# A change to a kernel

A Trainium2 kernel in raw Bass. Each change is traced through the code before it is run; then its result is given, and at the end why.

## The inputs

From the reference program:

~~~python
D_MODEL = 1024
BATCH = 1
SEQ = 256
DEPTH = 1
SB_WIDTH = D_MODEL // 2
SB_HEAD_DIM = 64
SB_HEADS = SB_WIDTH // SB_HEAD_DIM
SB_BLOCK = 128
HGRN_WIDTH = D_MODEL // 2
HGRN_HEAD_DIM = 128
HGRN_HEADS = HGRN_WIDTH // HGRN_HEAD_DIM
HGRN_CHUNK = 64
N_EXPERTS = 32
TOP_K = 4
D_FF = D_MODEL
SWIGLU_ALPHA = 1.702
SWIGLU_LIMIT = 7.0
EXPERT_BLOCK = 128
DEEPNORM_ALPHA = (2 * DEPTH) ** 0.25
DEEPNORM_BETA = (8 * DEPTH) ** -0.25
LN_EPS = 1e-5
RMS_EPS = 1e-6
IN_SPLITS = (SB_WIDTH, SB_WIDTH, SB_WIDTH, HGRN_WIDTH, HGRN_WIDTH, HGRN_WIDTH, HGRN_WIDTH, D_MODEL, D_MODEL)
IN_WIDTH = sum(IN_SPLITS)
D_CONV = D_MODEL
CONV_A_WIDTH = 3
EXPAND = 2
D_INNER = EXPAND * D_MODEL
HEAD_DIM = 64
N_HEADS = D_INNER // HEAD_DIM
N_GROUPS = 4
D_STATE = 128
SSD_CONV_WIDTH = 4
CHUNK = 128
D_XBC = D_INNER + 2 * N_GROUPS * D_STATE
D_FF_2 = 2816
FFN_CONV_WIDTH = 3
N_IN = 2 * D_MODEL + 3 * D_CONV + D_INNER + D_XBC + N_HEADS
EPS = 1e-5
DT_MIN = 1e-3
DT_MAX = 1e-1
def setup_inputs(seed=0):
    out = dict(first_inputs(seed))
    for name, value in second_inputs(seed + 1).items():
        if name != "x":
            out[name + "_2"] = value
    return out
def setup_inputs(seed=0):
    import zlib
    import numpy as np
    out = dict(_drawn_inputs(seed))
    spreads = {}
    factors = {'hgrn_lb_logits': 8.0,
     'hgrn_norm_g': 4.742,
     'router_b': 4.801,
     'expert_b_up': 8.0,
     'expert_b_down': 8.0,
     'ssd_conv_b_2': 4.252,
     'd_skip_2': 8.0,
     'ssd_norm_w_2': 5.812,
     'norm_ffn_w_2': 4.445,
     'ffn_conv_b_2': 6.36,
     'final_norm_w_2': 2.781}
    for name, (base, spread) in spreads.items():
        noise = np.random.default_rng([zlib.crc32(name.encode()), seed]).standard_normal(out[name].shape)
        drawn = base * np.exp(spread * noise) if base else spread * noise
        out[name] = __import__('jax').numpy.asarray(drawn.astype(out[name].dtype))
    for name, factor in factors.items():
        out[name] = (out[name] * factor).astype(out[name].dtype)
    return out
~~~

## The kernel

This version passes the check below. Parts that the changes do not touch are left out, as marked.

~~~python
from collections import namedtuple
from contextlib import ExitStack
import numpy as np
import concourse.bass as bass
from concourse import mybir
from concourse.alu_op_type import AluOpType as ALU
FP32 = mybir.dt.float32
F32R = mybir.dt.float32r
INT32 = mybir.dt.int32
ACT = mybir.ActivationFunctionType
LOG_EXP = "natural_log_exp_and_others"
AX = mybir.AxisListType
P = 128
T = 256
TT = T // P
D = 1024
KD = D // P
COLS = 256
# ... lines 19 to 58 left out
        self.eng, self.sem, self.n = eng, sem, 0
# ... lines 60 to 63 left out
    def wait(self, n=None):
# ... lines 65 to 70 left out
        self.lo_done = sem(f"{name}_lo_done")
        self.gemm_done = sem(f"{name}_gemm_done")
# ... lines 73 to 87 left out
    def w(self, s, kt, cols):
        return (self.w_hi[:, s, 0:kt * cols].rearrange("p (k n) -> p k n", k=kt),
                self.w_lo[:, s, 0:kt * cols].rearrange("p (k n) -> p k n", k=kt))
# ... lines 91 to 96 left out
        self.hi_done, self.lo_done, self.gemm_done = sem("m1_hi_done"), sem("m1_lo_done"), sem("m1_gemm_done")
# ... lines 98 to 114 left out
    def w(self, n, kt, cols):
        return (self.w_hi[:, n % RING, 0:kt * cols].rearrange("p (k n) -> p k n", k=kt),
                self.low(n)[:, 0:kt * cols].rearrange("p (k n) -> p k n", k=kt))
def product3(pe, out, lhs, rhs, start, stop, shared=False):
    (ah, al), (bh, bl) = lhs, rhs
    pe.matmul(out, lhsT=ah, rhs=bh, start=start, stop=False, skip_group_check=shared)
    pe.matmul(out, lhsT=ah, rhs=bl, start=False, stop=False, skip_group_check=shared)
    return pe.matmul(out, lhsT=al, rhs=bh, start=False, stop=stop, skip_group_check=shared)
def features_out(pe, bank, w, x, j, kt, first=True, last=True, wait_k=None):
    shared = not (first and last)
    for t in range(2):
        for k in range(kt):
            c = slice((2 * j + t) * P, (2 * j + t + 1) * P)
            if wait_k and t == 0:
                wait_k(k)
            m = product3(pe, bank[:, t * T:(t + 1) * T], (w[0][:, k, c], w[1][:, k, c]),
                         (x[0][:, k, :], x[1][:, k, :]), first and k == 0 and (t == 0 or not shared), last and k == kt - 1, shared)
    return m
# ... lines 133 to 143 left out
class LayerNorm:
# ... lines 145 to 150 left out
    def centre(self, t, sources, centred=None):
        self.dve.wait_ge(self.var_ready, t + 1)
        n = D // len(sources)
        for c, x in enumerate(sources):
            ins = self.dve.scalar_tensor_tensor(out=self.h[:, t, n * c:n * c + n], in0=x, scalar=self.mv[:, t, 0:1],
# ... lines 156 to 160 left out
    def scale(self, t):
# ... lines 162 to 166 left out
    own.add(act.activation(tmp, src, ACT.Ln, scale=scale, bias=bias))
    own.wait()
    act.activation(dst, tmp, ACT.Exp, scale=-0.5).then_inc(signal, 1)
def mixer1(nc, A, s, out_dbg=None):
    with ExitStack() as ctx:
        def sb(name, shape, dt=FP32):
            return ctx.enter_context(nc.sbuf_tensor(name, shape, dt))
        sems = []
        def sem(name):
            sems.append(nc.alloc_semaphore(name))
            return sems[-1]
# ... lines 178 to 202 left out
        def C(name):
            return s.con[:, SHARED.index(name), :] if name in SHARED else con1[:, MIXER1.index(name), :]
# ... lines 205 to 222 left out
        st = FrontStream(s, sem, w_hi, spare, spare_low)
# ... lines 224 to 266 left out
        def split_lo(dve, n):
            if n < N_UNITS:
                st.lo(dve, n)
# ... lines 270 to 343 left out
        def scalar(act):
# ... lines 345 to 438 left out
            act.activation(E, E, ACT.Exp, scale=-0.5).then_inc(rstd_ready, 1)
            split_hi(act, NW + 3)
            act.wait_ge(o_gated, 1)
            for h in range(4):
                act.activation(hg_hi[:, h, :], Q4[:, h, :], ACT.Copy, scale=half_g[:, h:h + 1]).then_inc(hg_hi_done, 1)
# ... lines 444 to 447 left out
            for c in range(4):
                act.wait_ge(hgr_out, c + 1)
                act.activation(pair(x_hi, c), pair(gates, c), ACT.Copy, scale=0.5).then_inc(merged_hi, 1)
# ... lines 451 to 465 left out
        def vector(dve):
# ... lines 467 to 475 left out
            dve.tensor_scalar(alpha_identity[:, :], C("identity"), DEEPNORM_ALPHA, None, op0=ALU.mult).then_inc(alpha_ready, 1)
            for c in range(4):
                dve.wait_ge(tr_hi, c + 1)
                sl = slice(2 * c, 2 * c + 2)
                dve.tensor_tensor(x_lo[:, sl, :].rearrange("p a t -> p (a t)"), s.bank[2 + c][:, :],
                                  x_hi[:, sl, :].rearrange("p a t -> p (a t)").bitcast(FP32), ALU.subtract).then_inc(tr_free, 1)
            for i in range(2):
                dve.wait_ge((first_hi, st.hi_done)[i], 1)
                dve.tensor_tensor(half_unit(st.low(0), i), half_unit(st.raw(0), i), half_unit(w_hi[:, 0, :], i).bitcast(FP32),
                                  ALU.subtract).then_inc((first_lo, st.lo_done)[i], 1)
            for n in range(1, RING):
                split_lo(dve, n)
            diag = lambda name: C(name).unsqueeze(1).unsqueeze(1).to_broadcast([P, 4, 2, P])
            def softplus(g):
                dve.wait_ge(sp_raw, g + 1)
                sync_step(dve.scalar_tensor_tensor(out=spl_flat, in0=z_flat, scalar=0.0, in1=spl_flat, op0=ALU.max, op1=ALU.add))
                dve.tensor_tensor(spl[:, :, 0:3:2, :], spl[:, :, 0:3:2, :], diag("strict_upper"), ALU.mult).then_inc(sp_ready, 1)
# ... lines 493 to 498 left out
            def low(dst, bank, hi, ready, signal):
                dve.wait_ge(ready[0], ready[1])
                dve.tensor_tensor(dst, bank, hi.bitcast(FP32), ALU.subtract).then_inc(signal, 1)
# ... lines 502 to 507 left out
            dve.tensor_copy(s.rows[0:16, 0, :].rearrange("p (a c) -> p a c", a=2),
                            s.dskip[0:16, :].unsqueeze(2).to_broadcast([16, 2, 64])).then_inc(rows_zero, 1)
# ... lines 510 to 521 left out
            dve.tensor_tensor(lb[:, 1, :], l1, lb[:, 4, :], ALU.subtract).then_inc(cols_ready, 1)
# ... lines 523 to 536 left out
            dve.tensor_copy(anti, C("identity")[:, ::-1]).then_inc(anti_ready, 1)
# ... lines 538 to 548 left out
                    step(dve.tensor_tensor_scan(hb[:, h, c], C("ones"), hlf[:, h, c], 0.0, op0=ALU.mult, op1=ALU.add))
# ... lines 550 to 556 left out
            def exponent_args(j):
                if j == 0:
                    last = hb[:, :, P - 1:P].to_broadcast([P, 4, P])
                    dve.tensor_tensor(E4[:, :, 0:P], last, hb[:, :, 0:P], ALU.subtract).then_inc(e_args, 1)
                    dve.tensor_copy(E4[:, :, P:T], hb[:, :, P:T]).then_inc(e_args, 1)
                else:
# ... lines 563 to 565 left out
                    dve.tensor_tensor(e0, ref, b0, ALU.subtract).then_inc(e_args, 1)
                    dve.tensor_tensor(e1, b1, ref, ALU.subtract).then_inc(e_args, 1)
# ... lines 568 to 574 left out
            for j in range(10):
                n = 12 + j
                if j < 8:
# ... lines 578 to 586 left out
                    else:
                        h = HALVES[j - 1]
                        dve.tensor_tensor(Q[:, 0:512].rearrange("p (n h) -> p n h", h=h), halves(q_f, h)[1], halves(E, h)[1], ALU.mult).then_inc(qk_ready, 1)
                        for t in range(TT):
                            c = slice(t * P, (t + 1) * P)
                            dst = k_pairs[:, :, ::-1] if t else k_pairs
                            ins = dve.tensor_tensor(head_halves(dst, h)[0], head_halves(hk[:, :, c], h)[0], head_halves(E4[:, :, c], h)[0], ALU.mult)
                            if t:
                                ins.then_inc(qk_ready, 1)
# ... lines 596 to 621 left out
            def gated_product(c, g):
                b = NW + c
                dve.wait_ge(st.gemm_done, b + 1)
# ... lines 625 to 632 left out
            for h in range(4):
                dve.wait_ge(hg_hi_done, h + 1)
                dve.scalar_tensor_tensor(out=hg_lo[:, h, :], in0=Q4[:, h, :], scalar=half_g[:, h:h + 1],
                                         in1=hg_hi[:, h, :].bitcast(FP32), op0=ALU.mult, op1=ALU.subtract).then_inc(hg_done, 1)
# ... lines 637 to 640 left out
            for c in range(4):
# ... lines 642 to 646 left out
                dve.scalar_tensor_tensor(out=pair(x_lo, c), in0=pair(gates, c), scalar=0.5, in1=pair(x_hi, c).bitcast(FP32),
                                         op0=ALU.mult, op1=ALU.subtract).then_inc(merged_done, 1)
# ... lines 649 to 659 left out
            dve.wait_ge(st.gemm_done, NW + 10)
# ... lines 661 to 683 left out
                step(dve.tensor_tensor_scan(rank, C("ones")[:, 0:N_EXPERTS], eq, 0.0, op0=ALU.mult, op1=ALU.add))
# ... lines 685 to 698 left out
            dve.wait_ge(st.gemm_done, NW + 12)
# ... lines 700 to 734 left out
        def tensor(pe):
# ... lines 736 to 748 left out
            def gemm(n):
                st_w = st.w(n, KD, COLS)
                pe.wait_ge(st.lo_done, n + 1)
# ... lines 752 to 756 left out
                else:
                    wait_bank(pe, n)
                    features_out(pe, s.bank[n % 2], st_w, (x_hi, x_lo), 0, KD).then_inc(st.gemm_done, 1)
# ... lines 760 to 795 left out
            def first_gemm():
                hi, lo = st.w(0, KD, COLS)
                for t in range(TT):
                    c, out = slice(t * P, t * P + P), s.bank[0][:, T * t:T * t + T]
                    for w, x in ((hi, x_hi), (hi, x_lo), (lo, x_hi)):
                        for k in range(KD):
                            if k == 0 and x is x_hi:
                                pe.wait_ge((first_lo, st.lo_done)[t] if w is lo else (first_hi, st.hi_done)[t], 1)
# ... lines 804 to 808 left out
                m.then_inc(st.gemm_done, 1)
# ... lines 810 to 818 left out
            for i in range(3):
                pe.transpose(s.bank[6][:, P * i:P * i + P], s.rows[:, i, :], C("identity")).then_inc(tr_done, 1)
# ... lines 821 to 873 left out
            def branch(u, between=None):
# ... lines 875 to 877 left out
                pe.wait_ge(st.lo_done, n + 1)
                for j in range(2):
                    b = NW + 2 * u + j
                    wait_bank(pe, b)
                    features_out(pe, s.bank[b % 2], w, x, j, 4).then_inc(st.gemm_done, 1)
# ... lines 883 to 916 left out
            for u in range(NO_UNITS):
                n, c, kh = NW + NB_UNITS + u, u // 2, u % 2
                pe.wait_ge(st.lo_done, n + 1)
# ... lines 920 to 958 left out
            pe.matmul(s.bank[3][:, 0:N_EXPERTS], lhsT=C("ones"), rhs=m1, start=False, stop=True).then_inc(pos_mm, 1)
# ... lines 960 to 962 left out
def experts(nc, A, s):
    UNITS = EXPERT_UNITS
    DVE_STEPS = 5 + 2 * 2
    with ExitStack() as ctx:
        def sb(name, shape, dt=FP32):
            return ctx.enter_context(nc.sbuf_tensor(name, shape, dt))
        sems = []
        def sem(name):
            sems.append(nc.alloc_semaphore(name))
            return sems[-1]
# ... lines 973 to 998 left out
        C = lambda name: s.con[:, SHARED.index(name), :]
# ... lines 1000 to 1053 left out
        def act_step(act, i, last=False):
# ... lines 1055 to 1058 left out
            for b in range(2):
                act.wait_ge(glu_ready, i * 2 + b + 1)
                act.activation(tanh[:, b, :, :], pre[:, b, :, 0, :], ACT.Tanh, scale=0.851).then_inc(tanh_ready, 1)
# ... lines 1062 to 1071 left out
            act.activation(y_rows[:, :], U[0][:, :], ACT.Copy, scale=0.5).then_inc(y_out, 1)
# ... lines 1073 to 1090 left out
        def vector_steps(dve, steps):
# ... lines 1092 to 1116 left out
            def step(i, last=False):
# ... lines 1118 to 1120 left out
                for b in range(2):
                    both = pre[:, b, :, :, :]
                    dve.wait_ge(turned, i * 2 + b + 1)
                    dve.tensor_tensor(both.rearrange("p g k n -> p (g k) n").rearrange("p a (h n) -> p a h n", h=2),
                                      TB[b][:, :].rearrange("p (a h n) -> p a h n", a=4, h=2),
                                      bias_now[:, :, 2 * b:2 * b + 2].unsqueeze(3).to_broadcast([P, 4, 2, SLOTS]), ALU.add).then_inc(bank_t_read, 1)
# ... lines 1127 to 1165 left out
        def tensor_steps(pe, first):
# ... lines 1167 to 1211 left out
            def turn(b):
                for gk in range(4):
                    m = pe.transpose(TB[b][:, P * gk:P * gk + P], up_rows[:, b, gk:512:4], C("identity"))
                m.then_inc(turned, 1)
# ... lines 1216 to 1312 left out
def mixer2(nc, A, s):
    XBC_TAPS, A_TAPS, N_HEADS, N_GROUPS = 4, 3, 32, 4
    with ExitStack() as ctx:
        def sb(name, shape, dt=FP32):
            return ctx.enter_context(nc.sbuf_tensor(name, shape, dt))
        sems = []
        def sem(name):
            sems.append(nc.alloc_semaphore(name))
            return sems[-1]
# ... lines 1322 to 1343 left out
        C = lambda name: s.con[:, SHARED.index(name), :]
        diag = rstd
        diag = diag[:, :].rearrange("p (t c) -> p t c", t=TT)
        squares_of_h = zt[:, 4:8, :].rearrange("p a t -> p (a t)")
        st = s.back
        evac_sem = [sem(f"m3_evac{i}") for i in range(4)]
# ... lines 1350 to 1361 left out
        merged, merged_hi, merged_done, out_first, h_done = (sem("m3_" + n) for n in (
            "merged", "merged_hi", "merged_done", "out_first", "h_done"))
        s.h_done = h_done
# ... lines 1365 to 1382 left out
        def split_lo(dve, n):
            st.lo(dve, n // 3, n % 3, KD * COLS)
# ... lines 1385 to 1407 left out
        def gpsimd(pool):
# ... lines 1409 to 1412 left out
            pool.wait_ge(evac_sem[2], 4)
            pool.wait_ge(evac_sem[1], 4)
            pool.wait_ge(evac_sem[0], 4)
# ... lines 1416 to 1422 left out
            for g in range(N_GROUPS):
                y = xbc[:, 4 * g:4 * g + 4, :].rearrange("p a t -> p (a t)")
                pool.wait_ge(y_ready, 4 * g + 4)
                pool.wait_ge(evac_sem[(33 + 2 * g) % 3], use_of[33 + 2 * g] + 1)
                pool.wait_ge(evac_sem[(32 + 2 * g) % 3], use_of[32 + 2 * g] + 1)
# ... lines 1428 to 1433 left out
                pool.tensor_tensor(xbc[:, 4 * g:4 * g + 4, :], xbc[:, 4 * g:4 * g + 4, :],
                                   rstd[:, :].unsqueeze(1).to_broadcast([P, 4, T]), ALU.mult).then_inc(normed, 1)
        def scalar(act):
# ... lines 1437 to 1440 left out
            for t in range(TT):
# ... lines 1442 to 1446 left out
                act.activation(diag[:, t, :], C("identity"), ACT.Copy, scale=mv[:, t, 2:3]).then_inc(diag_ready, 1)
            for k in range(KD):
                act.wait_ge(ut_mm, k // 2 + 1)
                act.activation(u_hi[:, k, :], s.bank[3 + k // 2][:, T * (k % 2):T * (k % 2) + T], ACT.Copy, scale=s.col("norm_mix_w_2", k)).then_inc(ut_hi, 1)
# ... lines 1451 to 1462 left out
            def evac(n, dst, func, scale=1.0, signal=None):
                act.wait_ge(st.gemm_done, n + 1)
                act.activation(dst, s.bank[bank_of[n]][:, :], func, scale=scale).then_inc(signal or evac_sem[bank_of[n]], 1)
# ... lines 1466 to 1471 left out
            for n in range(12, 24):
                m = n - 12
                act.wait_ge(st.gemm_done, n + 1)
                for t in range(2):
                    act.activation(xbc[:, 2 * m + t, :], s.bank[n % 3][:, T * t:T * t + T], ACT.Identity,
                                   scale=s.col("ssd_conv_w_2", 24 * 3 + 2 * m + t), bias=s.col("ssd_conv_b_2", 2 * m + t)).then_inc(tap_done, 1)
                split_hi(act, n + 3)
                act.wait_ge(evac_sem[n % 3], use_of[n] + 1)
# ... lines 1480 to 1482 left out
            def decays(p):
# ... lines 1484 to 1493 left out
                act.activation(both, both, ACT.Exp, scale=-1.0).then_inc(decay_ready, 1)
            def group_squares(g):
                act.wait_ge(gated, g + 1)
                for c in range(2):
                    act.activation(squares[c], pair(xbc, 2 * g + c), ACT.Square, scale=0.5).then_inc(squared, 1)
            def group_rstd(g):
# ... lines 1500 to 1505 left out
                act.activation(rstd[:, :], rstd[:, :], ACT.Exp, scale=-0.5).then_inc(rstd_ready, 1)
            def group_hi(g):
                act.wait_ge(normed, g + 1)
                if g == 2:
                    act.wait_ge(st.gemm_done, 44)
                dst = ya_hi if g < 2 else u_hi
                for i in range(4):
                    act.activation(dst[:, 4 * (g % 2) + i, :], xbc[:, 4 * g + i, :], ACT.Copy,
                                   scale=half_w[:, 4 * g + i:4 * g + i + 1]).then_inc(y_hi, 1)
            for n in range(24, 44):
# ... lines 1516 to 1521 left out
                elif n < 32:
                    act.wait_ge(st.gemm_done, n + 1)
# ... lines 1524 to 1546 left out
            for n in range(45, 55):
                if n < 51:
                    split_hi(act, n + 3)
                if 48 <= n < 52:
                    act.wait_ge(merged, n - 47)
                    act.activation(pair(ya_hi, n - 48), pair(gates, n - 44), ACT.Copy, scale=0.5).then_inc(merged_hi, 1)
                if n >= 51:
                    split_hi(act, n + 3)
        def vector(dve):
# ... lines 1556 to 1560 left out
            dve.tensor_tensor(w_dt_lo[:, :, :], w_dt[:, :, :], w_dt_hi[:, :, :].bitcast(FP32), ALU.subtract).then_inc(w_dt_split, 1)
            for k in range(KD):
                dve.wait_ge(ut_hi, 2 * (k // 2) + 2)
                dve.scalar_tensor_tensor(out=u_lo[:, k, :], in0=s.bank[3 + k // 2][:, T * (k % 2):T * (k % 2) + T], scalar=s.col("norm_mix_w_2", k),
                                         in1=u_hi[:, k, :].bitcast(FP32), op0=ALU.mult, op1=ALU.subtract).then_inc(ut_lo, 1)
# ... lines 1566 to 1569 left out
            dve.tensor_tensor(dt[:, :, :], s.bank[7][:, 0:64].rearrange("p (t h) -> p t h", t=TT),
                              dt_bias[:, :].unsqueeze(1).to_broadcast([P, TT, N_HEADS]), ALU.add).then_inc(dt_raw, 1)
# ... lines 1572 to 1578 left out
            def conv_a_part(j):
                dve.wait_ge(cv_ready, 4)
                for d in range(A_TAPS):
                    for i in range(2):
# ... lines 1583 to 1586 left out
                        else:
                            ins = dve.scalar_tensor_tensor(out=o[:, d:T], in0=x[:, 0:T - d], scalar=w, in1=o[:, d:T], op0=ALU.mult, op1=ALU.add)
                            if d == A_TAPS - 1 and i == 1:
                                ins.then_inc(conv_a, 1)
# ... lines 1591 to 1593 left out
            def ya_low(j):
                dve.wait_ge(ya_hi_done, j + 1)
                dve.tensor_tensor(pair(ya_lo, j), pair(bcv, j), pair(ya_hi, j).bitcast(FP32), ALU.subtract).then_inc(ya_done, 1)
            for n in range(12, 24):
                m = n - 12
                dve.wait_ge(tap_done, 2 * m + 2)
                for d in range(1, XBC_TAPS):
                    for t in range(2):
                        f = 2 * m + t
                        o = xbc[:, f, d:T]
                        ins = dve.scalar_tensor_tensor(out=o, in0=s.bank[n % 3][:, T * t:T * t + T - d], scalar=s.col("ssd_conv_w_2", 24 * (3 - d) + f),
                                                       in1=o, op0=ALU.mult, op1=ALU.add)
                        if d == XBC_TAPS - 1 and t == 1:
                            ins.then_inc(evac_sem[n % 3], 1)
                        else:
                            step(ins)
                    own.wait()
                split_lo(dve, n + 3)
# ... lines 1612 to 1622 left out
            def x_tokens(f):
                t, q = f // 4, f % 4
                dve.wait_ge(xt_mm, f + 1)
                dve.tensor_tensor(x_tok[:, t, 512 * q:512 * q + 512].rearrange("p (h d) -> p h d", d=64),
                                  s.bank[3 + f % 4][:, :].rearrange("p (h d) -> p h d", d=64),
                                  dt[:, t, 8 * q:8 * q + 8].unsqueeze(2).to_broadcast([P, 8, 64]), ALU.mult).then_inc(xtok_ready, 1)
            def weigh(p):
                dve.wait_ge(decay_ready, p + 1)
                m = decay[:, p % 2, :, :]
                dve.tensor_tensor(m, m, cbm[:, p // 4, :].unsqueeze(1).to_broadcast([P, 2, 384]), ALU.mult).then_inc(m_ready, 1)
# ... lines 1633 to 1636 left out
            def group_lo(g):
                dst_hi, dst_lo = (ya_hi, ya_lo) if g < 2 else (u_hi, u_lo)
                for i in range(4):
                    dve.wait_ge(y_hi, 4 * g + i + 1)
                    k = 4 * (g % 2) + i
                    dve.scalar_tensor_tensor(out=dst_lo[:, k, :], in0=xbc[:, 4 * g + i, :], scalar=half_w[:, 4 * g + i:4 * g + i + 1],
                                             in1=dst_hi[:, k, :].bitcast(FP32), op0=ALU.mult, op1=ALU.subtract).then_inc(y_done, 1)
            for n in range(24, 44):
                if n == 24:
                    ya_low(3)
                if n == 25:
# ... lines 1648 to 1650 left out
                    lo = slice(N_HEADS, 2 * N_HEADS)
                    step(dve.tensor_tensor(pick[0:2 * N_HEADS, :], C("identity")[0:2 * N_HEADS, 0:N_HEADS], C("identity")[0:2 * N_HEADS, lo], ALU.add))
                    own.wait()
                    dve.tensor_tensor(acum[lo, :], s.bank[7][lo, P:P + T], acum[lo, :].bitcast(FP32), ALU.subtract).then_inc(shift_ready, 1)
# ... lines 1655 to 1662 left out
                if 28 <= n < 32:
                    g = pair(gates, n - 28)
                    dve.wait_ge(st.gemm_done, n + 1)
                    dve.scalar_tensor_tensor(out=g, in0=g, scalar=1.0, in1=s.bank[b][:, :], op0=ALU.add, op1=ALU.mult).then_inc(evac_sem[b], 1)
                if 32 <= n < 40:
                    g = pair(zt, n - 32)
                    dve.wait_ge(z_tanh, n - 31)
                    dve.scalar_tensor_tensor(out=g, in0=g, scalar=1.0, in1=s.bank[b][:, :], op0=ALU.add, op1=ALU.mult).then_inc(evac_sem[b], 1)
                split_lo(dve, n + 3)
# ... lines 1672 to 1676 left out
            split_lo(dve, 47)
            group_lo(3)
            for n in range(45, 52):
                if n >= 48:
                    cb, b = S_OUT[n - 44][0], bank_of[n]
                    g, a = pair(gates, 4 + cb), pair(gates, cb)
                    dve.wait_ge(st.gemm_done, n + 1)
                    dve.scalar_tensor_tensor(out=g, in0=g, scalar=1.0, in1=s.bank[b][:, :], op0=ALU.add, op1=ALU.mult).then_inc(evac_sem[b], 1)
                    dve.wait_ge(evac_sem[b], use_of[n] + 1)
                    dve.tensor_tensor(g, g, a, ALU.add).then_inc(merged, 1)
                    dve.wait_ge(merged_hi, cb + 1)
                    dve.scalar_tensor_tensor(out=pair(ya_lo, cb), in0=g, scalar=0.5, in1=pair(ya_hi, cb).bitcast(FP32),
                                             op0=ALU.mult, op1=ALU.subtract).then_inc(merged_done, 1)
                split_lo(dve, n + 3)
            split_lo(dve, 55)
            for c in range(2):
                for t in range(TT):
                    if t == 0:
                        dve.wait_ge(out_first, c + 1)
                    else:
# ... lines 1697 to 1703 stand in the diff
            pe.wait_ge(s.h_ready, 2)
            for t in range(TT):
                pe.wait_ge(diag_ready, t + 1)
                for k in range(KD):
                    m = pe.matmul(s.bank[3 + k // 2][:, T * (k % 2) + P * t:T * (k % 2) + P * t + P], lhsT=s.h[:, t, k * P:k * P + P], rhs=diag[:, t, :], start=True, stop=True)
                    if t == 1 and k % 2:
                        m.then_inc(ut_mm, 1)
            def gemm(q, i, bank, x, first=True, last=True, used=None, wait_k=None):
                pe.wait_ge(st.lo_done, q * 3 + i + 1)
                if first and not (isinstance(used, int) and used == 0):
                    pe.wait_ge(evac_sem[bank], used)
                features_out(pe, s.bank[bank], st.w(i, KD, COLS), x, 0, KD, first, last, wait_k).then_inc(st.gemm_done, 1)
            def unit(n, x, **kw):
                gemm(n // 3, n % 3, bank_of[n], x, used=use_of[n], **kw)
# ... lines 1718 to 1720 left out
            for k in range(KD):
                m = product3(pe, s.bank[7][0:N_HEADS, P:P + T], (w_dt_hi[:, k, :], w_dt_lo[:, k, :]), (u_hi[:, k, :], u_lo[:, k, :]), k == 0, k == KD - 1)
# ... lines 1723 to 1725 left out
            for t in range(TT):
                m = pe.transpose(s.bank[7][:, 32 * t:32 * t + 32], dt_heads[:, P * t:P * t + P], C("identity")[0:N_HEADS, 0:N_HEADS])
            m.then_inc(dt_mm, 1)
            unit(2, u)
            with pe.Fori(1, 8) as q:
                for i in range(3):
                    gemm(q, i, i, u, used=q)
            def row_sums(p):
                if p >= 2:
                    pe.wait_ge(decay_ready, p - 1)
                for hh in range(2):
                    h = 2 * p + hh
                    out, head = s.bank[3 + p % 2][:, T * hh:T * hh + T], pick[:, h:h + 1].to_broadcast([P, P])
                    m = pe.matmul(out, lhsT=head, rhs=acum[:, :], start=True, stop=True)
                m.then_inc(row_mm, 1)
            def scan_out(p):
# ... lines 1742 to 1744 left out
                for hh in range(2):
                    r, f = slice(64 * hh, 64 * hh + 64), slice(64 * (2 * p + hh), 64 * (2 * p + hh) + 64)
# ... lines 1747 to 1760 left out
            for n in range(24, 28):
# ... lines 1762 to 1777 left out
                if n in (26, 27):
                    for f in range(4 * (n - 26), 4 * (n - 26) + 4):
# ... lines 1780 to 1783 left out
                        for i in range(4):
                            m = pe.transpose(s.bank[3 + f % 4][:, P * i:P * i + P], xbc[:, 4 * q + i, P * t:P * t + P], C("identity"))
# ... lines 1786 to 1809 left out
            pe.wait_ge(y_done, 16)
            for n in range(48, 52):
                unit(n, u, first=False)
            def merged_part(part, k):
                if part == 0:
                    pe.wait_ge(merged_done, k // 2 + 1)
                return ya[part][:, k, :]
            for n in range(52, 56):
                c, kh = O_OUT[n - 52]
# ... lines 1819 to 1824 stand in the diff
    KF = D_FF // P
    UP_UNITS, DOWN_K = 2 * D_FF // COLS, (4, 4, 4, 4, 4, 2)
    N_UNITS = UP_UNITS + 2 * len(DOWN_K)
    with ExitStack() as ctx:
        def sb(name, shape, dt=FP32):
            return ctx.enter_context(nc.sbuf_tensor(name, shape, dt))
        sems = []
        def sem(name):
            sems.append(nc.alloc_semaphore(name))
            return sems[-1]
        v_hi, v_lo = sb("v_hi", [P, KD, T], F32R), sb("v_lo", [P, KD, T], F32R)
        h1 = sb("h1", [P, KF, T])
        prod = sb("h1_h3", [P, 2, 2, T])
        p_hi, p_lo = sb("p_hi", [P, KF, T], F32R), sb("p_lo", [P, KF, T], F32R)
        fw = sb("final_norm_w", [P, D])
        mv = sb("rms4_mv", [P, 2 * TT, 5])
        diag = sb("diag4", [P, TT, P])
        C = lambda name: s.con[:, SHARED.index(name), :]
        st, BASE = s.back, 56
        evac_sem = [sem(f"m4_evac{i}") for i in range(4)]
        (fw_loaded, summed, r_ready, diag_ready, vt_mm, vt_hi, vt_lo, tap_done, h1_ready, p_ready, p_hi_done, out_first,
         act_own, dve_own, weighted, out_ready, stored) = (sem("m4_" + n) for n in (
# ... lines 1847 to 1852 stand in the diff
        DOWN = [(c, k) for c in range(2) for k in range(len(DOWN_K))]
        def size(n):
            return KD * COLS if n < UP_UNITS else DOWN_K[DOWN[n - UP_UNITS][1]] * 512
        def split_hi(act, n):
            if n < N_UNITS:
                st.hi(act, (BASE + n) // 3, (BASE + n) % 3, size(n), BASE + n - 2)
        def split_lo(dve, n):
            if n < N_UNITS:
                st.lo(dve, (BASE + n) // 3, (BASE + n) % 3, size(n))
        def pair(t, c):
# ... lines 1863 to 1868 stand in the diff
            if c == 0:
                own.wait()
                own.add(act.activation(mv[:, TT * i + t, 2:3], mv[:, TT * i + t, 0:1], ACT.Identity, scale=1.0 / D, bias=s.eps_ln))
        def root_of(act, own, i, t):
            own.wait()
            m = mv[:, TT * i + t, :]
            inverse_root(act, own, m[:, 4:5], m[:, 3:4], m[:, 1:2], 1.0 / D, m[:, 2:3], r_ready)
            act.wait_ge(r_ready, TT * i + t + 1)
        def sync(sp):
            w_up = A["w_up_2"][0].rearrange("(k p) n -> p k n", p=P)
            w_down = A["w_down_2"][0].rearrange("(k p) n -> p k n", p=P)
            for n in range(N_UNITS):
                if n < UP_UNITS:
                    st.load(sp, (BASE + n) // 3, (BASE + n) % 3, w_up[:, :, COLS * n:COLS * n + COLS], KD, COLS)
                    if n == 6:
                        sp.wait_ge(s.h_done, 4)
                        sp.dma_start(fw[:, :], A["final_norm_w_2"].partition_broadcast(P)).then_inc(fw_loaded, 16)
                else:
                    c, k = DOWN[n - UP_UNITS]
                    st.load(sp, (BASE + n) // 3, (BASE + n) % 3, w_down[:, 4 * k:4 * k + DOWN_K[k], 512 * c:512 * c + 512], DOWN_K[k], 512)
            sp.wait_ge(out_ready, 1)
            sp.dma_start(s.out[0, 0:P, :], result[:, 0, :]).then_inc(stored, 16)
            sp.wait_ge(last_scaled, 1)
            sp.dma_start(s.out[0, P:T, 0:512], half(result, 1, 0)).then_inc(stored, 16)
            sp.wait_ge(out_ready, 2)
            sp.dma_start(s.out[0, P:T, 512:D], half(result, 1, 1)).then_inc(stored, 16)
            sp.wait_ge(stored, 48)
        def gpsimd(pool):
            pass
        def scalar(act):
# ... lines 1899 to 1923 stand in the diff
                    act.wait_ge(p_ready, c + 1)
                    act.activation(pair(p_hi, c), prod[:, c % 2, :, :].rearrange("p a t -> p (a t)"), ACT.Copy).then_inc(p_hi_done, 1)
            for n in range(UP_UNITS, N_UNITS):
                split_hi(act, n + 3)
            act.preload_act_table_set(LOG_EXP)
            for c in range(2):
                for t in range(TT):
                    square_half(act, own, 1, t, c, summed)
                    if c:
                        root_of(act, own, 1, t)
                        act.wait_ge(weighted, 2 * c + t + 1)
                        if t == 0:
                            act.activation(result[:, 0, :], result[:, 0, :], ACT.Copy, scale=mv[:, TT, 4:5]).then_inc(out_ready, 1)
                        else:
# ... lines 1938 to 1956 stand in the diff
                            else:
                                own.add(ins)
                        own.wait()
                else:
                    c = n - UP_UNITS // 2
                    dve.wait_ge(st.gemm_done, BASE + n + 1)
                    dve.wait_ge(h1_ready, c + 1)
                    if c >= 2:
                        dve.wait_ge(p_hi_done, c - 1)
                    pr = prod[:, c % 2, :, :].rearrange("p a t -> p (a t)")
                    dve.tensor_tensor(pr, s.bank[n % 3][:, :], pair(h1, c), ALU.mult).then_inc(p_ready, 1)
                    dve.wait_ge(p_ready, c + 1)
                    dve.wait_ge(p_hi_done, c + 1)
                    dve.tensor_tensor(pair(p_lo, c), pr, pair(p_hi, c).bitcast(FP32), ALU.subtract).then_inc(evac_sem[n % 3], 1)
                split_lo(dve, n + 3)
            for n in range(UP_UNITS, N_UNITS):
                split_lo(dve, n + 3)
                c, k = DOWN[n - UP_UNITS]
                if k == len(DOWN_K) - 1:
                    if c == 0:
                        dve.wait_ge(fw_loaded, 16)
                    for t in range(TT):
                        if t == 0:
                            dve.wait_ge(out_first, c + 1)
                        else:
                            dve.wait_ge(st.gemm_done, BASE + n + 1)
                        dve.tensor_tensor(half(s.h, t, c), half(s.h, t, c), s.bank[4 + 2 * c + t][:, :], ALU.add).then_inc(summed, 1)
                        dve.wait_ge(summed, 2 * c + t + 1)
                        dve.tensor_tensor(half(result, t, c), half(s.h, t, c), fw[:, 512 * c:512 * c + 512], ALU.mult).then_inc(weighted, 1)
            dve.wait_ge(r_ready, 2 * TT)
# ... lines 1987 to 2008 stand in the diff
            up(UP_UNITS // 3, 0, UP_UNITS // 3)
            def wait_features(kk):
                for f in range(4 * kk, 4 * kk + DOWN_K[kk], 2):
                    u = UP_UNITS // 2 + f // 2
                    pe.wait_ge(evac_sem[u % 3], u // 3 + 1)
            for n in range(UP_UNITS, N_UNITS):
                c, kk = DOWN[n - UP_UNITS]
                pe.wait_ge(st.lo_done, BASE + n + 1)
                if c == 0:
                    wait_features(kk)
                rows_out(pe, s.bank[4 + 2 * c:6 + 2 * c], st.w((BASE + n) % 3, DOWN_K[kk], 512), DOWN_K[kk], lambda part, k: (p_hi, p_lo)[part][:, 4 * kk + k, :],
                         kk == 0, kk == len(DOWN_K) - 1, out_first, st.gemm_done)
        return Programs(sync, gpsimd, scalar, vector, tensor)
def whole_block(nc, A, out):
    with ExitStack() as ctx:
        def sb(name, shape, dt=FP32):
            return ctx.enter_context(nc.sbuf_tensor(name, shape, dt))
        s = Shared()
        s.bank = [ctx.enter_context(nc.psum_tensor(f"bank{i}", [P, 512], FP32)) for i in range(8)]
        with nc.sbuf_tensor("raw_low_parts", [P, RING, KD * COLS], F32R) as s.raw_low:
            pass
        s.raw = sb("raw_weights", [P, RING, KD * COLS])
# ... lines 2031 to 2039 left out
        s.row_map = {"norm_mix_w_2": (0, 32, 8), "ssd_norm_w_2": (0, 40, 16), "conv_a_w_2": (0, 56, 24),
                     "ssd_conv_b_2": (0, 80, 24), "hgrn_lb_logits": (0, 104, 8), "hgrn_norm_g": (0, 112, 4),
                     "ssd_conv_w_2": (1, 0, 96), "norm_ffn_w_2": (2, 0, 8), "ffn_conv_w_2": (2, 8, 66),
# ... lines 2043 to 2047 left out
        s.col = lambda name, i: colrange(name, i, 1)
# ... lines 2049 to 2061 left out
        def load_first(sp, i):
            c0 = 2 * D + COLS * i
            w = A["w_in_2"][0].rearrange("(k p) n -> p k n", p=P)[:, :, c0:c0 + COLS]
# ... lines 2065 to 2156 left out
~~~

## The check

Each version is built for the chip and then run in the instruction-level simulator with its race detector on. The run must end, and the outputs must be finite and agree with the reference within bounds. A version can fail by a data race, a semaphore race, a deadlock, NaN or inf, wrong values, a read of memory that it has not written, or a refusal by the build. The simulator fills memory that was never written with NaN and refuses most reads of bytes that still belong to an earlier tile.

## Change 1, to the kernel above

~~~diff
--- before.py
+++ after.py
@@ -1697,7 +1697,10 @@
                         dve.wait_ge(st.gemm_done, 52 + 2 * c + 2)
                     hc = s.h[:, t, 512 * c:512 * c + 512]
                     dve.tensor_tensor(hc, hc, s.bank[4 + 2 * c + t][:, :], ALU.add).then_inc(h_done, 1)
-                split_lo(dve, 56 + c)
+                if c == 0:
+                    split_lo(dve, 56)
+                    s.raw_low_half(dve, 0)
+                    split_lo(dve, 57)
         def tensor(pe):
             for i in range(6):
                 pe.matmul(s.bank[1][:, :], lhsT=C("identity"), rhs=s.con[:, 1:5, :].rearrange("p n c -> p (n c)"), start=True, stop=True)
@@ -1819,6 +1822,9 @@
                 pe.wait_ge(st.lo_done, n + 1)
                 rows_out(pe, s.bank[4 + 2 * c:6 + 2 * c], st.w(n % 3, 4, 512), 4, lambda part, k: merged_part(part, 4 * kh + k),
                          kh == 0, kh == 1, out_first, st.gemm_done)
+                if n == 54:
+                    for t in range(TT):
+                        s.turn_h(pe, t, 0)
         return Programs(sync, gpsimd, scalar, vector, tensor)
 def ffn(nc, A, s):
     D_FF, TAPS = 2816, 3
@@ -1847,6 +1853,12 @@
             "fw_loaded", "summed", "r_ready", "diag_ready", "vt_mm", "vt_hi", "vt_lo", "tap_done", "h1_ready", "p_ready",
             "p_hi_done", "out_first", "act_own", "dve_own", "weighted", "out_ready", "stored"))
         last_scaled = sem("m4_last_scaled")
+        raw_lo, bc_mm, bc_ready, rescaled, rescaled_hi, out_scaled = (sem("m4_" + n) for n in (
+            "raw_lo", "bc_mm", "bc_ready", "rescaled", "rescaled_hi", "out_scaled"))
+        RAW_UNITS = 3
+        raw_v_hi, raw_v_lo = p_hi[:, 0:KD, :], p_lo[:, 0:KD, :]
+        root_rows = sb("root_rows", [P, T])
+        scaled_v = h1[:, KF - KD:KF, :]
         h1_flat = h1[:, :, :].rearrange("p a t -> p (a t)")
         squares_of_h = (prod[:, 0, :, :].rearrange("p a t -> p (a t)"), h1_flat[:, 2048:2560])
         result = h1_flat[:, 0:2048].rearrange("p (t d) -> p t d", t=TT)
@@ -1863,6 +1875,26 @@
             return t[:, 2 * c:2 * c + 2, :].rearrange("p a t -> p (a t)")
         def half(x, t, c):
             return x[:, t, 512 * c:512 * c + 512]
+        def up_of(n, t):
+            return prod[:, n % 2, t, :] if n < RAW_UNITS else s.bank[n % 3][:, T * t:T * t + T]
+        def turned(k):
+            return s.bank[3 + k // 2][:, T * (k % 2):T * (k % 2) + T]
+        def turn_h(pe, t, c):
+            pe.wait_ge(s.h_done, 2 * c + t + 1)
+            for k in range(4 * c, 4 * c + 4):
+                m = pe.transpose(turned(k)[:, P * t:P * t + P], s.h[:, t, k * P:k * P + P], C("identity"))
+            m.then_inc(vt_mm, 1)
+        s.turn_h = turn_h
+        def raw_high_half(act, c):
+            act.wait_ge(vt_mm, 2 * c + 2)
+            for k in range(4 * c, 4 * c + 4):
+                act.activation(raw_v_hi[:, k, :], turned(k), ACT.Copy, scale=s.col("norm_ffn_w_2", k)).then_inc(vt_hi, 1)
+        def raw_low_half(dve, c):
+            for k in range(4 * c, 4 * c + 4):
+                dve.wait_ge(vt_hi, k + 1)
+                dve.scalar_tensor_tensor(out=raw_v_lo[:, k, :], in0=turned(k), scalar=s.col("norm_ffn_w_2", k),
+                                         in1=raw_v_hi[:, k, :].bitcast(FP32), op0=ALU.mult, op1=ALU.subtract).then_inc(raw_lo, 1)
+        s.raw_low_half = raw_low_half
         def square_half(act, own, i, t, c, done):
             act.wait_ge(done, 2 * c + t + 1)
             own.add(act.activation(squares_of_h[i], half(s.h, t, c), ACT.Square, accum_out=mv[:, TT * i + t, c:c + 1]))
@@ -1899,25 +1931,34 @@
             own = Count(act, act_own)
             act.preload_act_table_set(LOG_EXP)
             for c in range(2):
+                if c:
+                    raw_high_half(act, c)
                 for t in range(TT):
                     square_half(act, own, 0, t, c, s.h_done)
                     if c:
                         root_of(act, own, 0, t)
                         act.activation(diag[:, t, :], C("identity"), ACT.Copy, scale=mv[:, t, 4:5]).then_inc(diag_ready, 1)
-            for k in range(KD):
-                act.wait_ge(vt_mm, k // 2 + 1)
-                act.activation(v_hi[:, k, :], s.bank[3 + k // 2][:, T * (k % 2):T * (k % 2) + T], ACT.Copy, scale=s.col("norm_ffn_w_2", k)).then_inc(vt_hi, 1)
+                if c == 0:
+                    raw_high_half(act, c)
             split_hi(act, 2)
+            act.wait_ge(bc_mm, 1)
+            act.activation(root_rows[:, :], s.bank[7][:, 0:T], ACT.Copy).then_inc(bc_ready, 1)
             for n in range(UP_UNITS):
                 act.wait_ge(st.gemm_done, BASE + n + 1)
                 if n < UP_UNITS // 2:
+                    if n < RAW_UNITS:
+                        act.wait_ge(out_scaled, n + 1)
                     for t in range(2):
                         f = 2 * n + t
-                        act.activation(h1[:, f, :], s.bank[n % 3][:, T * t:T * t + T], ACT.Identity,
+                        act.activation(h1[:, f, :], up_of(n, t), ACT.Identity,
                                        scale=s.col("ffn_conv_w_2", KF * (TAPS - 1) + f), bias=s.col("ffn_conv_b_2", f)).then_inc(tap_done, 1)
                     split_hi(act, n + 3)
                     act.wait_ge(evac_sem[n % 3], n // 3 + 1)
                     act.activation(pair(h1, n), pair(h1, n), ACT.Silu).then_inc(h1_ready, 1)
+                    if n == 0:
+                        for k in range(KD):
+                            act.wait_ge(rescaled, k + 1)
+                            act.activation(v_hi[:, k, :], scaled_v[:, k, :], ACT.Copy).then_inc(rescaled_hi, 1)
                 else:
                     c = n - UP_UNITS // 2
                     split_hi(act, n + 3)
@@ -1938,19 +1979,33 @@
                             act.activation(half(result, 1, 1), half(result, 1, 1), ACT.Copy, scale=mv[:, TT + 1, 4:5]).then_inc(out_ready, 1)
         def vector(dve):
             own = Count(dve, dve_own)
-            for k in range(KD):
-                dve.wait_ge(vt_hi, 2 * (k // 2) + 2)
-                dve.scalar_tensor_tensor(out=v_lo[:, k, :], in0=s.bank[3 + k // 2][:, T * (k % 2):T * (k % 2) + T], scalar=s.col("norm_ffn_w_2", k),
-                                         in1=v_hi[:, k, :].bitcast(FP32), op0=ALU.mult, op1=ALU.subtract).then_inc(vt_lo, 1)
+            raw_low_half(dve, 1)
             split_lo(dve, 2)
+            dve.wait_ge(bc_ready, 1)
+            def rescale(k):
+                dve.scalar_tensor_tensor(out=scaled_v[:, k, :], in0=turned(k), scalar=s.col("norm_ffn_w_2", k), in1=root_rows[:, :],
+                                         op0=ALU.mult, op1=ALU.mult).then_inc(rescaled, 1)
             for n in range(UP_UNITS):
+                if n < RAW_UNITS:
+                    dve.wait_ge(st.gemm_done, BASE + n + 1)
+                    if n >= 2:
+                        dve.wait_ge(evac_sem[n - 2], 1)
+                    dve.tensor_tensor(prod[:, n % 2, :, :], s.bank[n % 3][:, :].rearrange("p (a t) -> p a t", a=2),
+                                      root_rows[:, :].unsqueeze(1).to_broadcast([P, 2, T]), ALU.mult).then_inc(out_scaled, 1)
+                    if n == 0:
+                        for k in range(KD):
+                            rescale(k)
+                    if n == 1:
+                        for k in range(KD):
+                            dve.wait_ge(rescaled_hi, k + 1)
+                            dve.tensor_tensor(v_lo[:, k, :], scaled_v[:, k, :], v_hi[:, k, :].bitcast(FP32), ALU.subtract).then_inc(vt_lo, 1)
                 if n < UP_UNITS // 2:
                     dve.wait_ge(tap_done, 2 * n + 2)
                     for d in range(1, TAPS):
                         for t in range(2):
                             f = 2 * n + t
                             o = h1[:, f, d:T]
-                            ins = dve.scalar_tensor_tensor(out=o, in0=s.bank[n % 3][:, T * t:T * t + T - d], scalar=s.col("ffn_conv_w_2", KF * (TAPS - 1 - d) + f),
+                            ins = dve.scalar_tensor_tensor(out=o, in0=up_of(n, t)[:, 0:T - d], scalar=s.col("ffn_conv_w_2", KF * (TAPS - 1 - d) + f),
                                                            in1=o, op0=ALU.mult, op1=ALU.add)
                             if d == TAPS - 1 and t == 1:
                                 ins.then_inc(evac_sem[n % 3], 1)
@@ -1987,22 +2042,34 @@
             dve.wait_ge(weighted, 4)
             dve.tensor_scalar(half(result, 1, 0), half(result, 1, 0), mv[:, TT + 1, 4:5], None, op0=ALU.mult).then_inc(last_scaled, 1)
         def tensor(pe):
-            pe.wait_ge(s.h_done, 3)
-            for t in range(TT):
-                pe.wait_ge(diag_ready, t + 1)
-                for k in range(KD):
-                    m = pe.matmul(s.bank[3 + k // 2][:, T * (k % 2) + P * t:T * (k % 2) + P * t + P], lhsT=s.h[:, t, k * P:k * P + P], rhs=diag[:, t, :], start=True, stop=True)
-                    if t == 1 and k % 2:
-                        m.then_inc(vt_mm, 1)
             v = (v_hi, v_lo)
-            def up(q, i, used, wait_k=None):
+            def up(q, i, used, x=v):
                 pe.wait_ge(st.lo_done, q * 3 + i + 1 + BASE)
                 if not (isinstance(used, int) and used == 0):
                     pe.wait_ge(evac_sem[i], used)
-                features_out(pe, s.bank[i], st.w((BASE + i) % 3, KD, COLS), v, 0, KD, wait_k=wait_k).then_inc(st.gemm_done, 1)
-            up(0, 0, 0, lambda k: pe.wait_ge(vt_lo, k + 1))
-            for i in range(1, 3):
-                up(0, i, 0)
+                features_out(pe, s.bank[i], st.w((BASE + i) % 3, KD, COLS), x, 0, KD).then_inc(st.gemm_done, 1)
+            raw_v = (raw_v_hi, raw_v_lo)
+            w = st.w(BASE % 3, KD, COLS)
+            def first_up(c):
+                for t in range(2):
+                    for k in range(4 * c, 4 * c + 4):
+                        pe.wait_ge(raw_lo, k + 1)
+                        f = slice(P * t, P * t + P)
+                        m = product3(pe, s.bank[0][:, T * t:T * t + T], (w[0][:, k, f], w[1][:, k, f]), (raw_v_hi[:, k, :], raw_v_lo[:, k, :]),
+                                     k == 0 and t == 0, k == KD - 1, True)
+                return m
+            pe.wait_ge(st.lo_done, BASE + 1)
+            first_up(0)
+            for t in range(TT):
+                turn_h(pe, t, 1)
+            first_up(1).then_inc(st.gemm_done, 1)
+            for t in range(TT):
+                pe.wait_ge(diag_ready, t + 1)
+                m = pe.matmul(s.bank[7][:, P * t:P * t + P], lhsT=C("ones"), rhs=diag[:, t, :], start=True, stop=True)
+            m.then_inc(bc_mm, 1)
+            for i in range(1, RAW_UNITS):
+                up(0, i, 0, x=raw_v)
+            pe.wait_ge(vt_lo, KD)
             with pe.Fori(1, UP_UNITS // 3) as q:
                 for i in range(3):
                     up(q, i, q)
~~~

### Trace

**1. Hunks.**
- H1, `mixer2` VectorE: `split_lo(dve, 57)` moves to `c == 0`, after the new `s.raw_low_half(dve, 0)`.
- H2, `mixer2` TensorE: after unit 54, `s.turn_h(pe, t, 0)` transposes `s.h` into banks 3 and 4.
- H3: six new semaphores, `root_rows` (1 KiB per partition); `raw_v_hi/lo` alias `p_hi/p_lo[:, 0:8]`; `scaled_v` aliases `h1[:, 14:22]`.
- H4: helpers; `turned(k)` is bank `3 + k // 2`, columns `256 * (k % 2)` onward; `vt_mm`, `vt_hi`, `raw_lo`.
- H5, `ffn` ScalarE: `raw_high_half`, copy of bank 7 to `root_rows`, `up_of`, `v_hi` from `scaled_v`.
- H6, `ffn` VectorE: the wait `vt_hi >= 2 * (k // 2) + 2` is removed; `raw_low_half(dve, 1)`, scaling into `prod`, `rescale`, `v_lo`.
- H7, `ffn` TensorE: the `h_done >= 3` wait and the diag matmuls are removed; `first_up` into bank 0, transposes into banks 5 and 6, a ones matmul into bank 7.

**2. Does the moved VectorE work form a wait cycle?** `raw_low_half(dve, 0)` needs `vt_hi >= 1..4`, which comes from the `ffn` ScalarE program after `vt_mm >= 2`. TensorE gives `vt_mm` 1 and 2 after unit 54, each behind `h_done >= 1, 2`. VectorE raises those in the `c == 0` trip, before the new call.

ScalarE must first finish `mixer2`, whose last calls are `split_hi` of 54..57. In the `ffn` form `st.hi` takes `BASE + n - 2`, so unit 57 wants `gemm_done >= 55`, the end of unit 54. Unit 54 needs `lo_done >= 55`, given before the `c` loop. Unit 55 needs `lo_done >= 56` from `split_lo(dve, 55)`, also before the loop. The bodies of `st.hi` and `st.lo` are left out. The printed waits show no cycle.

**3. Do the transposes overwrite banks still in use?** Half 0 writes banks 3 and 4. Bank 4 is read by the add for `c = 0, t = 0`, which raises `h_done` to 1; `turn_h(pe, 0, 0)` waits for `h_done >= 1`.

Half 1 writes banks 5 and 6. Bank 5 was read at `h_done = 2`, bank 6 at `h_done = 3`, and `turn_h(pe, 0, 1)` waits for `h_done >= 3`. VectorE's add at `c = 1, t = 1` reads bank 7, which neither half touches. Bank 3's earlier readers depend on `bank_of`, which is left out.

**4. Do TensorE and ScalarE overlap on the turned banks?** `vt_mm` increments once per `(t, c)`, on the last transpose: values 1, 2 for half 0 and 3, 4 for half 1. `raw_high_half` waits for `2 * c + 2`, so 2 and 4. Both token halves of each bank are complete by then.

**5. Do ScalarE and VectorE overlap on a turned bank?** ScalarE, `c = 0`, issues four activations with no wait between them:

| k | reads | `vt_hi` after |
|---|---|---|
| 0 | bank 3, columns 0:256 | 1 |
| 1 | bank 3, columns 256:512 | 2 |
| 2 | bank 4, columns 0:256 | 3 |
| 3 | bank 4, columns 256:512 | 4 |

VectorE runs `dve.wait_ge(vt_hi, k + 1)` and then reads `in0=turned(k)` on all 128 partitions. At `k = 0` the wait passes at `vt_hi = 1`. VectorE then reads bank 3, columns 0:256, while ScalarE's `k = 1` activation reads bank 3, columns 256:512. That activation waits on nothing from VectorE, and VectorE does not wait for value 2.

The removed wait, `2 * (k // 2) + 2`, gave 2, 2, 4, 4, 6, 6, 8, 8: VectorE entered a bank only after ScalarE had finished both halves. The new values are 1, 2, 3, 4. For odd `k` they agree; for even `k` they are one short.

Can an earlier VectorE wait cover the gap? Before the call stands `split_lo(dve, 56)`, which depends on ScalarE's `split_hi` of unit 56. That is in the `mixer2` program, ahead of `raw_high_half` on ScalarE, so it cannot imply `vt_hi >= 2`.

The Trainium skill, "PSUM — Partial Sum Buffer", states that two different engines on one bank and quadrant at once raise `PSUM_COLLISION`, a ScalarE read against a VectorE read included, also at disjoint columns. The pair at `k = 0/1` on bank 3 is therefore an unordered bank conflict. It repeats at `k = 2/3` on bank 4, `k = 4/5` on bank 5 (`vt_hi = 5`) and `k = 6/7` on bank 6 (`vt_hi = 7`).

**6. `first_up` accumulation.** `start` is set only at `k == 0 and t == 0`. The same page gives this idiom: one first matmul clears the bits of the bank, and the group at `t = 1` uses disjoint columns 256:512, finds its bits clear and overwrites. The transposes between the halves target banks 5 and 6, so bank 0 keeps its bits. Each `k` waits for `raw_lo >= k + 1`, which follows `vt_hi >= k + 1`, so both operands are written.

**7. Bank 7 and `root_rows`.** The ones matmul waits for `diag_ready >= t + 1`. It also follows `turn_h(pe, 1, 1)`, which waited for `h_done >= 4`, the add that last read bank 7. Column `P*t + n` receives the inverse root of token `n` on every partition. ScalarE copies after `bc_mm >= 1`; VectorE reads after `bc_ready >= 1`.

**8. `prod` reuse.** `squares_of_h[0]` is `prod[:, 0]`. ScalarE's squares are awaited by `own.wait()` in `root_of`, ahead of `bc_ready`, so the write at `n = 0` is later. At `n = 1` slot 1 is fresh. At `n = 2` slot 0 is rewritten after `evac_sem[0] >= 1`, the last tap read of unit 0, itself behind `tap_done >= 2`. For units 0..2 only VectorE reads banks 0..2, so `evac_sem` still frees them.

**9. `scaled_v` and `v`.** `rescale` reads banks 3..6 after `bc_ready`, later on ScalarE than its last read of them. `v_hi[k]` waits for `rescaled >= k + 1`; `v_lo[k]` waits for `rescaled_hi >= k + 1`; TensorE waits for `vt_lo >= 8`. ScalarE's `k` loop at `n = 0` follows `evac_sem[0] >= 1`, which VectorE gives before it needs `rescaled_hi`, so no cycle forms. `h1[:, 14]` is rewritten at `n = 7` after `gemm_done >= 64`, which lies behind `vt_lo >= 8`.

**10. Aliases and operands.** `p_hi[:, 0:2]` is rewritten at `n = 11` after `gemm_done >= 68`; the raw units end at 59. `p_hi` and `p_lo` are now written while `mixer2` still runs; whether their bytes overlap a `mixer2` tensor is decided in lines left out. Each new VectorE instruction has one PSUM tensor input, and every operand starts at partition 0.

**11. Weighing.** The only fault shown by printed lines is step 5: for even `k`, `dve.wait_ge(vt_hi, k + 1)` leaves VectorE's read unordered against ScalarE's next read of the same bank. The missing order holds on every schedule, and it is first met on bank 3 at the end of `mixer2`, before any later step. The run should stop there with a PSUM bank conflict.

Verdict before the run: it fails with a data race (chance of passing: 10 in 100).

### Result

The version failed with a data race.

~~~text
PsumBankConflict: PSUM bank conflict (core 0): DVE READ(bank3) and the earlier Activation READ(bank3) both use PSUM bank 3, partitions 0-31, and nothing orders them: the earlier instruction is Activation instruction #685 and engine DVE is only synchronized with Activation instructions through #684.
Prior Instruction I-4437 : ACT Activation out=[dt.float32r@p_hi_set+256:[[5632, 128], [1, 256]]] in=[dt.float32@bank3_set+256:[[512, 128], [1, 256]], 0, dt.float32@parameter_cols_set+257:[[384, 128], [1, 1]], 0] func=ActivationFunctionType.Copy  update:S[m4_vt_hi]++1
Current Instruction I-5349 : DVE TensorScalarPtr wait:S[m4_vt_hi]>=1 out=[dt.float32r@p_lo_set:[[5632, 128], [1, 256]]] in=[dt.float32@bank3_set:[[512, 128], [1, 256]], dt.float32@parameter_cols_set+256:[[384, 128], [1, 1]], dt.float32@p_hi_set:[[5632, 128], [1, 256]]] op0=AluOpType.mult reverse0=False op1=AluOpType.subtract reverse1=False apply_transpose=False is_tensor_scalar_addr=False is_scalar_tensor_tensor=True is_tensor_tensor_scan=False negate_second_output=False  update:S[m4_raw_lo]++1
~~~

## Trying a fix

Step 5 found this fault. DVE I-5349 is the `k = 0` read of bank 3, released by `m4_vt_hi >= 1`; Activation I-4437 (#685) is the `k = 1` read, and DVE is synchronized only through #684. One line serves banks 3 to 6.

~~~diff
--- before.py
+++ after.py
@@ -1892,5 +1892,5 @@
         def raw_low_half(dve, c):
             for k in range(4 * c, 4 * c + 4):
-                dve.wait_ge(vt_hi, k + 1)
+                dve.wait_ge(vt_hi, 2 * (k // 2) + 2)
                 dve.scalar_tensor_tensor(out=raw_v_lo[:, k, :], in0=turned(k), scalar=s.col("norm_ffn_w_2", k),
                                          in1=raw_v_hi[:, k, :].bitcast(FP32), op0=ALU.mult, op1=ALU.subtract).then_inc(raw_lo, 1)
~~~

VectorE now waits for 2, 2, 4, 4 in half 0 and 6, 6, 8, 8 in half 1, so ScalarE has finished each bank first. Each half's four activations need only `vt_mm` and nothing from the low parts of that half, so no cycle forms. Later banks and aliases trace clean. The remaining risk is a fault hidden behind this one, such as `p_lo` bytes shared with a `mixer2` tensor in left-out lines. Chance of passing: 82 in 100.

The patched version passed the check.

The run confirms that the restored wait orders banks 3 to 6 and that no second fault shows in the simulator; the patched version was not run on a chip. The patch cures the fault. It gives up only the overlap of VectorE's even-`k` read with ScalarE's odd-`k` read in one bank, which was the fault itself. `rescale` needs no such wait of its own: it reads these banks after `bc_ready`, which ScalarE raises after its last read of them.

## Why change 1 failed

The rule that decides the case is that two engines on one bank and quadrant need an order, even for two reads of disjoint columns. It comes from the Trainium skill, "PSUM — Partial Sum Buffer". Before the change, `2 * (k // 2) + 2` protected these reads.

A run on the chip could go wrong too: by that page, overlapping reads raise `PSUM_COLLISION` and mostly return wrong data (not run for this kernel).

The trace in hindsight. The forecast of a data race was right, and step 5 decided it. The repeats on banks 4, 5 and 6 follow from the same arithmetic (not run separately). One sentence of step 10 is false, without effect on the verdict: not every new VectorE instruction has one PSUM tensor input, since the `v_lo` subtraction reads only `scaled_v` and `v_hi` in SBUF; at most one holds.

Step 2 rested on the left-out `st.hi` and `st.lo`, and carried the `ffn` argument `BASE + n - 2` over to `mixer2`'s `split_hi` as a guess. Step 3 rested on `bank_of`, step 10 on the left-out allocation. The patched version keeps all these lines and passes, so in the simulator it shows no wait cycle, no clash on bank 3 with earlier readers and no harmful overlap of `p_hi` or `p_lo` with `mixer2` tensors.

To carry over. When a change rewrites the wait between two engines' accesses, reads included, to PSUM slices that share a bank and quadrant, count the semaphore value per bank and quadrant, not per slice. Each access by one engine must be ordered before or after each access by the other. Where, as here, the first engine waits for nothing from the second, the second must wait until the first has finished its whole run of accesses there.
